# A change to a kernel

A Trainium2 kernel in raw Bass. Each change is traced through the code before it is run; then its result is given, and at the end why.

## The inputs

From the reference program:

~~~python
D_MODEL = 1024
BATCH = 1
SEQ = 256
DEPTH = 1
DEC_BATCH = 8
DEC_SEQ = 1
PAST_LEN = 2048
PAGE_SIZE = 128
DN_HEADS = 8
DN_DK = 128
DN_DV = 128
DN_KEY = DN_HEADS * DN_DK
DN_VAL = DN_HEADS * DN_DV
QKV_DIM = 2 * DN_KEY + DN_VAL
SHORT_CONV = 4
CHUNK = 64
CONF_DIM = D_MODEL
CONF_CONV = 31
N_EXPERTS = 32
TOP_K = 4
D_FF = D_MODEL
SWIGLU_LIMIT = 7.0
SWIGLU_ALPHA = 1.702
MOE_BLOCK = 64
NORM_EPS = 1e-6
IN_SPLITS = (QKV_DIM, QKV_DIM + DN_VAL, QKV_DIM + DN_VAL + DN_HEADS, QKV_DIM + DN_VAL + 2 * DN_HEADS,
             QKV_DIM + DN_VAL + 2 * DN_HEADS + 2 * CONF_DIM)
IN_DIM = QKV_DIM + DN_VAL + 2 * DN_HEADS + 2 * CONF_DIM + 2 * D_MODEL
kernel_name = 'hybrid_gdn_conformer_moe_decoder_step'
_drawn_inputs = setup_inputs
def setup_inputs(seed: int = 0) -> dict:
    key = jax.random.key(seed)
    ks = iter(jax.random.split(key, 40))
    def nrm(shape, s):
        return jax.random.normal(next(ks), shape, jnp.float32) * s
    def gain(shape):
        return 1.0 + nrm(shape, 0.05)
    D = D_MODEL
    return {
        'x_prompt': nrm((BATCH, SEQ, D), 1.0),
        'x_sample': nrm((DEC_BATCH, DEC_SEQ, D), 1.0),
        'c_prompt': nrm((BATCH, D), 1.0),
        'c_sample': nrm((DEC_BATCH, D), 1.0),
        'state_dn': nrm((DEPTH, DEC_BATCH, DN_HEADS, DN_DK, DN_DV), 0.1),
        'state_qkv_conv': nrm((DEPTH, DEC_BATCH, SHORT_CONV - 1, QKV_DIM), 1.0),
        'state_glu_conv': nrm((DEPTH, DEC_BATCH, CONF_CONV - 1, CONF_DIM), 0.5),
        'w_ada': nrm((DEPTH, D, 6 * D), 0.5 * D ** -0.5),
        'b_ada': nrm((DEPTH, 6 * D), 0.02),
        'g_pre_mix': gain((DEPTH, D)),
        'g_post_mix': gain((DEPTH, D)),
        'g_pre_ffn': gain((DEPTH, D)),
        'g_post_ffn': gain((DEPTH, D)),
        'w_in': nrm((DEPTH, D, IN_DIM), D ** -0.5),
        'w_qkv_conv': nrm((DEPTH, SHORT_CONV, QKV_DIM), SHORT_CONV ** -0.5),
        'a_log': jnp.log(jax.random.uniform(next(ks), (DEPTH, DN_HEADS), jnp.float32, 1.0, 16.0)),
        'dt_bias': nrm((DEPTH, DN_HEADS), 0.1),
        'g_dn_norm': gain((DEPTH, DN_DV)),
        'w_dw_conv': nrm((DEPTH, CONF_CONV, CONF_DIM), CONF_CONV ** -0.5),
        'b_dw_conv': nrm((DEPTH, CONF_DIM), 0.02),
        'g_ln_conv': gain((DEPTH, CONF_DIM)),
        'b_ln_conv': nrm((DEPTH, CONF_DIM), 0.02),
        'w_pw_conv': nrm((DEPTH, CONF_DIM, D), CONF_DIM ** -0.5),
        'b_pw_conv': nrm((DEPTH, D), 0.02),
        'w_out': nrm((DEPTH, D, D), D ** -0.5),
        'w_router': nrm((DEPTH, D, N_EXPERTS), D ** -0.5),
        'b_router': nrm((DEPTH, N_EXPERTS), 0.01),
        'w_gate_up': nrm((DEPTH, N_EXPERTS, D, 2 * D_FF), D ** -0.5),
        'b_gate_up': nrm((DEPTH, N_EXPERTS, 2 * D_FF), 0.02),
        'w_down': nrm((DEPTH, N_EXPERTS, D_FF, D), D_FF ** -0.5),
        'b_down': nrm((DEPTH, N_EXPERTS, D), 0.02),
    }
def setup_inputs(seed=0):
    import zlib
    import numpy as np
    out = dict(_drawn_inputs(seed))
    spreads = {}
    factors = {'g_post_ffn': 4.042,
     'b_ln_conv': 3.699,
     'b_pw_conv': 3.78,
     'b_router': 2.749,
     'b_gate_up': 8.0,
     'b_down': 8.0}
    for name, (base, spread) in spreads.items():
        noise = np.random.default_rng([zlib.crc32(name.encode()), seed]).standard_normal(out[name].shape)
        drawn = base * np.exp(spread * noise) if base else spread * noise
        out[name] = __import__('jax').numpy.asarray(drawn.astype(out[name].dtype))
    for name, factor in factors.items():
        out[name] = (out[name] * factor).astype(out[name].dtype)
    return out
~~~

## The kernel

This version passes the check below. Parts that the changes do not touch are left out, as marked.

~~~python
import concourse.bass as bass
from concourse import mybir
from contextlib import ExitStack
F32 = mybir.dt.float32
F32R = mybir.dt.float32r
BF16 = mybir.dt.bfloat16
I32 = mybir.dt.int32
ALU = mybir.AluOpType
ACT = mybir.ActivationFunctionType
AX = mybir.AxisListType
P = 128
D = 1024
KD = D // P
NPR = 256
NDE = 8
NT = NPR + NDE
H = 8
CH = 128
NC = NPR // CH
# ... lines 20 to 22 left out
E = 32
TOPK = 4
# ... lines 25 to 31 stand in the diff
NSTG = 6
LIMIT, ALPHA = 7.0, 1.702
# ... lines 34 to 36 left out
BW = 512
CPB = BW // P
RING = 4
# ... lines 40 to 71 left out
C_ADA1, C_QKV, C_Z, C_UV, C_UG, C_GCV, C_ADA2, C_GDN, C_PW, C_OUT = 0, 16, 40, 48, 56, 64, 72, 104, 112, 120
def build(nc, A, O):
    ctx = ExitStack()
    with ctx:
        def sb(name, shape, dt=F32):
            return ctx.enter_context(nc.sbuf_tensor(name, shape, dt))
        def sem(name):
            return ctx.enter_context(nc.semaphore(name))
# ... lines 80 to 85 left out
        hT = sb("hT", [P, KD, NT])
        qT = sb("qT", [P, KD, NT])
# ... lines 88 to 90 left out
        row = sb("row", [P, 2, NT])
        cg = sb("cg", [P, 4, KD, 1 + NDE])
        phase1 = ExitStack()
        def sb(name, shape, dt=F32):
            return phase1.enter_context(nc.sbuf_tensor(name, shape, dt))
# ... lines 96 to 99 left out
        gdnT = sb("gdnT", [P, KD, NT])
        cvT = sb("cvT", [P, KD, NT])
# ... lines 102 to 112 left out
        S = sb("S", [P, H, P])
# ... lines 114 to 124 left out
        stP = plain.enter_context(nc.sbuf_tensor("stP", [P, NSTG, UW], F32))
# ... lines 126 to 128 left out
        def sb(name, shape, dt=F32):
            return moe.enter_context(nc.sbuf_tensor(name, shape, dt))
# ... lines 131 to 133 left out
        G = sb("G", [P, UW])
        nl = hT[:, :, :].rearrange("p k n -> p (k n)")[:, 0:4 * KD * CAP].rearrange(
            "p (i k n) -> p i k n", i=4, n=CAP)
        Xg = sb("Xg", [CAP, D])
# ... lines 138 to 145 stand in the diff
        top8 = sb("top8", [P, 3, 8])
        s3 = sb("s3", [P, 4, 3])
# ... lines 148 to 150 left out
        rk = sb("rk", [P, 3, NTAB])
        tg = sb("tg", [P, 3, NTAB, 2])
        rowk = sb("rowk", [P, 3, TOPK])
        rowi = sb("rowi", [P, 3, TOPK], I32)
        tabi = sb("tabi", [CAP, NTAB], I32)
        tabg = sb("tabg", [P, NTAB])
# ... lines 157 to 160 left out
        GT = cg[0:E, :, :, :].rearrange("e a k n -> e (a k n)")[:, 0:NT]
        ss = sb("ss", [P, 3, 1])
        rs = sb("rs", [P, 3, 1])
        ps = ctx.enter_context(nc.psum_tensor("ps", [P, 8, 512], F32))
        def par(name):
            return pv[:, PV[name][0]:PV[name][1]]
        def con(name):
            return cv[:, CV[name][0]:CV[name][1]]
        ident, upper = con("ident"), con("upper")
        def cxc(name):
            return cx[:, CX[name][0]:CX[name][1]]
        wflat = work[:, :, :].rearrange("p a b -> p (a b)")
# ... lines 173 to 179 left out
        dmask = qT[0:H * NDE, :, :].rearrange("p k n -> p (k n)")[:, 0:4 * 512].rearrange("p (s n) -> p s n", s=4)
        Sd = wflat.rearrange("p (n v) -> p n v", v=P)
        gu_raw = ring[:, :, :, :].rearrange("p s k n -> p (s k n)").rearrange("p (u n) -> p u n", n=UW)
        dn_raw = work[:, :, :].rearrange("p (u a) n -> p u (a n)", a=2)
        raw = lambda i: gu_raw[:, i, :] if i < GU else dn_raw[:, i - GU, :]
        gu_low = ringL[:, :, :, :].rearrange("p s k n -> p (s k n)").rearrange("p (u n) -> p u n", n=UW)
        dn_low = workL[:, :, :].rearrange("p (u a) n -> p u (a n)", a=2)
# ... lines 187 to 194 stand in the diff
        fbt = [G[:, 0:D], G[:, D:2 * D], nl.rearrange("p i k n -> p (i k n)")[:, 0:D]]
        x1t = work[:, 3:6, :]
        g2t = gu_raw.rearrange("p u n -> p (u n)")[:, 12 * D:15 * D].rearrange("p (t n) -> p t n", n=D)
        sqt = stP[:, 2, 0:D]
        in_c, in_pv, in_cv, in_x, in_mix, in_x2, in_sd = (
            sem(n) for n in ("in_c", "in_pv", "in_cv", "in_x", "in_mix", "in_x2", "in_sd"))
        ring_in = [sem(f"ring_in{i}") for i in range(RING)]
        chunk_done = sem("chunk_done")
        chunk_taken = sem("chunk_taken")
# ... lines 204 to 220 left out
        u_done = sem("u_done"); vn_ready = sem("vn_ready"); o_done = sem("o_done"); o_ready = sem("o_ready")
        s_done = sem("s_done"); s_ready = sem("s_ready")
# ... lines 223 to 228 left out
        ln_sums = sem("ln_sums"); ln_centred = sem("ln_centred"); ln_power = sem("ln_power")
        ln_norm = sem("ln_norm"); conf_ready = sem("conf_ready")
        og_sq = sem("og_sq"); og_ss = sem("og_ss"); og_root = sem("og_root")
        mg_sig = sem("mg_sig"); merged_ready = sem("merged_ready")
        m_sq = sem("m_sq"); m_ss = sem("m_ss"); m_root = sem("m_root")
# ... lines 234 to 240 stand in the diff
        rank_done = sem("rank_done"); gate_ready = sem("gate_ready"); gt_done = sem("gt_done"); gt_copied = sem("gt_copied")
        hot_ready = sem("hot_ready"); tab_done = sem("tab_done"); tab_ready = sem("tab_ready"); tab_dup = sem("tab_dup")
        novf_ready = sem("novf_ready"); rows_ready = sem("rows_ready"); bias_done = sem("bias_done"); bias_copied = sem("bias_copied")
        block_chain = sem("block_chain"); zero_out = sem("zero_out")
        hi_done = sem("hi_done"); lo_done = sem("lo_done"); unit_used = sem("unit_used")
        ga_copied = sem("ga_copied"); gd_copied = sem("gd_copied"); fold_done = sem("fold_done")
# ... lines 247 to 253 stand in the diff
        def overflow(eng, body):
            eng.wait_ge(novf_ready, 1)
            n = eng.value_load(obi[0:1, OVF:OVF + 1], min_val=0, max_val=OVF)
            with eng.Fori(0, OVF) as b:
                with eng.If(b < n):
                    body(b + E, b)
            return n
        def link(eng, chain, ins):
            chain[1] += 1
            ins.then_inc(chain[0], 1)
# ... lines 264 to 272 stand in the diff
        block = ctx.enter_context(nc.Block())
        @block.sync
        def _(sp):
            sp.dma_start(cT[:, :, :], A["cT"]).then_inc(in_c, 16)
            sp.dma_start(pv[:, :], A["pv"]).then_inc(in_pv, 16)
# ... lines 278 to 283 stand in the diff
                if j == 0:
                    sp.dma_start(hT[:, :, :], A["xT"]).then_inc(in_x, 16)
                    sp.dma_start(wba[:, :, :], A["wba"]).then_inc(in_mix, 16)
                    sp.dma_start(xD[:, :, :, :], A["qkv_state"]).then_inc(in_mix, 16)
                    sp.dma_start(uD[:, :, :, :], A["glu_state"]).then_inc(in_mix, 16)
                if j == 8:
                    sp.wait_ge(memset_done, 1)
                    sp.dma_start(A["yrows"][E * CAP:, :].rearrange("(n p) d -> p n d", p=P),
# ... lines 292 to 298 stand in the diff
            sp.dma_start(O["q_sample"], xD[:, :, :, :]).then_inc(out_st, 16)
# ... lines 300 to 303 left out
            sp.dma_start(O["s_sample"], wflat).then_inc(out_st, 16)
            sp.wait_ge(outer_done, 16)
            sp.dma_start(qT[:, :, :], A["xT"]).then_inc(in_x2, 16)
            wgu = A["gate_up"].rearrange("e (k p) n -> e p k n", p=P)
            wdn = A["down"].rearrange("e (u a p) n -> e p u a n", p=P, a=2)
            def load(e, i):
                if i < GU:
                    src, dst = wgu[e, :, i, :], raw(i)
                else:
                    src, dst = wdn[e, :, i - GU, :, :], work[:, 2 * (i - GU):2 * (i - GU) + 2, :]
                sp.dma_start(dst, src).then_inc(raw_in[i], 16)
            for i in range(GU):
# ... lines 316 to 326 stand in the diff
                for i in range(UNITS):
                    sp.wait_ge(unit_used, UNITS * blk - UNITS + i + 1)
# ... lines 329 to 332 left out
            sp.wait_ge(all_done, 1)
            for t, (t0, m) in enumerate(TILES):
                for dst, src in ((facc, "fbrows"), (g2t, "g2rows"), (x1t, "x1rows")):
                    sp.dma_start(dst[0:m, t, :], A[src][t0:t0 + m, :]).then_inc(resid_in, 16)
            for t, (t0, m) in enumerate(TILES):
                sp.wait_ge(out_ready, t + 1)
                sp.dma_start(O["y"][t0:t0 + m, :], facc[0:m, t, :]).then_inc(out_st, 16)
            sp.wait_ge(out_st, 16 * (6 + len(TILES)))
        @block.tensor
        def _(pe):
            def chunk(n, cols=NT, rhs=None):
                j = n // CPB
                if n % CPB == 0:
                    pe.wait_ge(ring_in[j % RING], 16 * (j // RING + 1))
                pe.wait_ge(chunk_taken, n if n in (C_QKV, C_GDN) else n - 1)
                rhs = hT if rhs is None else rhs
                for k in range(KD):
                    mm = pe.matmul(ps[:, n % 2, 0:cols], ring[:, j % RING, k, (n % CPB) * P:(n % CPB + 1) * P],
                                   rhs[:, k, 0:cols], start=(k == 0), stop=(k == KD - 1))
                mm.then_inc(chunk_done, 1)
# ... lines 353 to 412 left out
            for c in range(NC):
# ... lines 414 to 486 left out
                mm.then_inc(o_done, 1)
# ... lines 488 to 491 left out
            pe.wait_ge(s_ready, NC)
# ... lines 493 to 498 left out
            pe.wait_ge(o_ready, NC)
# ... lines 500 to 505 stand in the diff
            mm.then_inc(ln_sums, 1)
            pe.wait_ge(in_sd, 16)
# ... lines 508 to 517 left out
            pe.wait_ge(vn_ready, NC)
# ... lines 519 to 534 left out
            for n in range(C_OUT, NB * CPB):
                chunk(n, NT, vT)
            for i in range(2):
                pe.wait_ge(m_sq, i + 2)
                if i == 0:
                    pe.wait_ge(drow_copy, 1)
                for k in range(KD):
# ... lines 542 to 548 stand in the diff
                                   start=(k == 0), stop=(k == KD - 1))
            mm.then_inc(rl_done, 1)
            def to_rows(n, src, t0, m):
                if n >= 2:
                    pe.wait_ge(tm_copied, n - 1)
                for k in range(KD):
                    tr = pe.transpose(ps[0:m, 4 + 2 * (n % 2) + k // 4, (k % 4) * P:(k % 4 + 1) * P], src[:, k, t0:t0 + m], ident)
# ... lines 556 to 559 left out
            pe.wait_ge(in_moe, 4 * 16)
# ... lines 561 to 570 left out
            for n in range(6, 9):
                to_rows(n, hT, *TILES[n - 6])
            pe.wait_ge(gate_ready, 1)
            pe.wait_ge(tm_copied, 9)
            for t, (t0, m) in enumerate(TILES):
                mm = pe.transpose(ps[0:E, 4, t0:t0 + m], r3[0:m, 5, t, :], ident[0:m, 0:m])
            mm.then_inc(gt_done, 1)
# ... lines 578 to 595 stand in the diff
                for k in range(KD):
                    tr = pe.matmul(ps[:, 0, CAP * k:CAP * (k + 1)], Xg[:, k * P:(k + 1) * P], ident[0:CAP, 0:CAP],
                                   start=True, stop=True)
                tr.then_inc(xt_done, 1)
            def body(blk, e):
# ... lines 601 to 605 left out
                for i in range(GU):
                    pe.wait_ge(lo_done, UNITS * blk + i + 1)
# ... lines 608 to 637 left out
            pe.wait_ge(bias_copied, 3)
# ... lines 639 to 643 left out
        def _(act):
            chain = [act_chain, 0]
            def take(n):
# ... lines 647 to 653 stand in the diff
                    act.wait_ge(chunk_done, CPB * (ADA_BLOCKS[a - 1] + 1))
# ... lines 655 to 672 stand in the diff
            act.activation(ba[0:NDE, 2, :], ps[0:NDE, 3, 4 * H:6 * H], ACT.Copy).then_inc(logit_copy, 1)
            act.wait_ge(in_mix, 3 * 16)
            def silu_qkv(m):
                act.wait_ge(conv_done, m + 1)
                act.activation((qT, kT, vT)[m // KD][:, m % KD, :], qc[:, m % 4, :], ACT.Silu).then_inc(qkv_ready, 1)
            for m in range(NQKV):
                n = C_QKV + m
                take(n)
# ... lines 681 to 683 left out
                act.activation(xD[:, m, :, SC - 1], ps[:, n % 2, NPR:NT], ACT.Copy).then_inc(chunk_taken, 1)
# ... lines 685 to 696 left out
            def l2_sqrt(i):
# ... lines 698 to 700 left out
                act.activation(rt[:, i % 4, :], ps[:, 4 + i % 2, 0:NT], ACT.Sqrt,
                               bias=con("eps")[:, 1:2]).then_inc(l2_root, 1)
# ... lines 703 to 724 left out
            def fill(k):
                for _ in range(min(k, len(filler))):
                    what, n = filler.pop(0)
                    if what == "chunk":
# ... lines 729 to 731 left out
                        dst = gcvT[:, n - C_GCV, :] if n < C_ADA2 else gdnT[:, n - C_GDN, :]
# ... lines 733 to 738 left out
            for c in range(NC):
# ... lines 740 to 755 left out
                for l in range(LEVELS):
# ... lines 757 to 760 left out
                    for g in range(2):
# ... lines 762 to 766 left out
                        act.activation(bZ[:, 4 * g:4 * g + 4, :], half(2 + g), ACT.Copy).then_inc(z_copied, 1)
                    fill(1)
                fill(1)
                if c > 0:
                    act.wait_ge(w_done, c)
                    act.activation(bX[:, :, :], two(2), ACT.Copy, scale=-1.0).then_inc(w_ready, 1)
                act.wait_ge(u_done, c + 1)
                act.activation(bM[:, :, :], two(6), ACT.Copy).then_inc(vn_ready, 1)
                fill(1)
                act.wait_ge(o_done, c + 1)
                act.activation(vT[:, :, tok], two(4), ACT.Copy).then_inc(o_ready, 1)
            fill(99)
            d2 = lambda i: dcol[:, i, :, :].rearrange("p h b -> p (h b)")
            act.wait_ge(dbc_done, 1)
# ... lines 781 to 792 stand in the diff
            act.wait_ge(ln_norm, 1)
            for k in range(KD):
                ins = act.activation(cvT[:, k, :], cvT[:, k, :], ACT.Silu, scale=par("g_ln")[:, k:k + 1],
                                     bias=par("b_ln")[:, k:k + 1])
            ins.then_inc(conf_ready, 1)
            act.wait_ge(drow_done, 1)
            act.activation(drow[:, :, :], ps[0:H * NDE, 2, 192:448].rearrange("p (a n) -> p a n", a=2), ACT.Copy
                           ).then_inc(drow_copy, 1)
            act.wait_ge(delta_ready, 2)
            act.activation(kT[:, :, :], vT[:, :, :], ACT.Square).then_inc(og_sq, 1)
            for h in range(H):
                act.wait_ge(og_ss, h + 1)
                act.activation(kT[:, h, :], ps[:, 6 + h % 2, 0:NT], ACT.Sqrt, bias=con("eps")[:, 2:3]).then_inc(og_root, 1)
            for n in range(C_PW, C_OUT):
                take(n)
                act.activation(hT[:, n - C_PW, :], ps[:, n % 2, 0:NT], ACT.Identity,
                               bias=par("b_pw")[:, n - C_PW:n - C_PW + 1]).then_inc(chunk_taken, 1)
# ... lines 810 to 823 left out
            for n in range(9):
                t0, m = TILES[n % 3]
                act.wait_ge(tm_done, n + 1)
                dst = rowbuf[n % 4][0:m, :]
                if n >= 4:
                    act.wait_ge(rows_out[n % 4], 16 * (n // 4))
                b0 = 4 + 2 * (n % 2)
                act.activation(dst, ps[0:m, b0:b0 + 2, :].rearrange("p b n -> p (b n)"), ACT.Copy).then_inc(tm_copied, 1)
                act.wait_ge(tm_copied, n + 1)
                act.dma_start((A["h2rows"], A["x1rows"], A["g2rows"])[n // 3][t0:t0 + m, :], dst).then_inc(rows_out[n % 4], 16)
            act.wait_ge(gt_done, 1)
# ... lines 835 to 847 stand in the diff
            def rows_hi(blk):
                act.wait_ge(xt_done, blk + 1)
                act.activation(XS[:, :, 0:CAP], ps[:, 0, :].rearrange("p (k n) -> p k n", k=KD), ACT.Copy).then_inc(xsh_ready, 1)
            def rows_of(blk):
                act.wait_ge(unit_used, UNITS * blk + UNITS)
                act.activation(yl[:, :], ps[CAP:2 * CAP, 4:6, :].rearrange("p b n -> p (b n)"), ACT.Copy,
                               scale=gcol[CAP:2 * CAP, 0:1]).then_inc(yl_ready, 1)
            def body(blk, e):
# ... lines 856 to 859 left out
                act.wait_ge(unit_used, UNITS * blk + GU)
# ... lines 861 to 868 left out
                act.activation(AS[:, :, 0:CAP], nl[:, 2, :, :], ACT.Copy).then_inc(ash_ready, 1)
                rows_hi(blk + 1)
                hi(blk, GU + 3)
# ... lines 872 to 877 left out
                body(e, e)
# ... lines 879 to 885 stand in the diff
        @block.vector
        def _(dve):
# ... lines 888 to 904 stand in the diff
                    ins = dve.tensor_scalar(dst[:, k, 0:NPR], dst[:, k, 0:NPR], coef[:, k, 0:1], shift[:, k, 0:1],
                                            ALU.mult, ALU.add)
                return ins
            modulate(hT, cg[:, 0, :, :], adaT[:, 0, :, :]).then_inc(h_ready, 1)
# ... lines 909 to 912 left out
            for m in range(NQKV):
                n = C_QKV + m
                dve.wait_ge(chunk_taken, n + 1)
# ... lines 916 to 949 left out
            def conf_conv(n):
                for _ in range(min(n, len(taps))):
                    k, j = taps.pop(0)
                    out, src = cvT[:, k, 0:NPR], uP[:, k, j:j + NPR]
                    if j == 0:
                        dve.wait_ge(u_ready, k + 1)
                        ins = dve.tensor_scalar(out, src, wd[:, k, 0:1], par("b_dw")[:, k:k + 1], ALU.mult, ALU.add)
                    else:
                        dve.wait_ge(dve_chain, last[k])
                        ins = dve.scalar_tensor_tensor(out=out, in0=src, scalar=wd[:, k, j:j + 1], in1=out,
# ... lines 960 to 973 left out
            for i, src in ((0, 4), (1, 0)):
                ins = dve.tensor_tensor(bc8[:, i, :, :], ident[0:NDE, 0:NDE].unsqueeze(1).to_broadcast([NDE, H, NDE]),
# ... lines 976 to 981 left out
            for c in range(NC):
# ... lines 983 to 996 left out
                for h in range(H):
                    ins = dve.scalar_tensor_tensor(out=bA[:, h, :], in0=two(4)[:, h, :], scalar=tk[:, 0, c, h:h + 1],
# ... lines 999 to 1034 left out
                else:
                    dve.wait_ge(s_ready, c)
                    for h in range(H):
                        ins = dve.scalar_tensor_tensor(out=S[:, h, :], in0=S[:, h, :], scalar=gl[:, 0, h:h + 1],
                                                       in1=two(2)[:, h, :], op0=ALU.mult, op1=ALU.add)
                    ins.then_inc(s_ready, 1)
            conf_conv(len(taps))
            dve.wait_ge(chunk_done, C_GDN)
            for k in range(KD):
                dve.wait_ge(u_ready, k + 1)
                lk(dve.tensor_tensor(ctap[:, k % 2, :, :], uD[:, k, :, :], wd[:, k:k + 1, :].to_broadcast([P, NDE, CC]), ALU.mult))
                dve.tensor_reduce(dcv[:, k, :], ctap[:, k % 2, :, :], AX.X, ALU.add).then_inc(dcv_done, 1)
            dve.wait_ge(dcv_done, KD)
            dve.tensor_tensor(cvT[:, :, NPR:NT], dcv[:, :, :], par("b_dw").unsqueeze(2).to_broadcast([P, KD, NDE]),
# ... lines 1049 to 1055 stand in the diff
            dve.tensor_tensor(cvT[:, :, :], cvT[:, :, :], allrow, ALU.mult).then_inc(ln_norm, 1)
            dve.wait_ge(sk_done, 1)
# ... lines 1058 to 1100 left out
            for k in range(KD):
                ins = dve.scalar_tensor_tensor(out=qT[:, k, 0:NPR], in0=kT[:, k, 0:NPR], scalar=cg[:, 1, k, 0:1],
# ... lines 1103 to 1110 left out
            for k in range(KD):
                ins = dve.tensor_scalar(hT[:, k, 0:NPR], hT[:, k, 0:NPR], cg[:, 2, k, 0:1], adaT[:, 3, k, 0:1],
                                        ALU.mult, ALU.add)
            ins.then_inc(h2_ready, 1)
            R = lambda i: r3[:, i, :, :]
# ... lines 1116 to 1130 left out
            def running(dst, src):
                for t in range(3):
                    ins = dve.tensor_tensor_scan(r3[:, dst, t, :], ones[:, 0:E], r3[:, src, t, :], 0.0, ALU.mult, ALU.add)
# ... lines 1134 to 1144 left out
            dve.tensor_copy(hT[:, :, 0:NPR], cg[:, 3, :, 0:1].to_broadcast([P, KD, NPR])).then_inc(gt_spread, 1)
            lk(running(6, 3))
            dve.wait_ge(rl_exp, 1)
            lk(dve.tensor_tensor(R(4), R(4), R(3), ALU.mult))
            lk(dve.tensor_reduce(s3[:, 2, :], R(4), AX.X, ALU.add))
            lk(dve.tensor_scalar(s3[:, 2, :], s3[:, 2, :], 0.5, None, ALU.max))
            lk(dve.reciprocal(s3[:, 3, :], s3[:, 2, :]))
            dve.tensor_tensor(R(5), R(4), b3(s3[:, 3, :]), ALU.mult).then_inc(gate_ready, 1)
            dve.wait_ge(gate_ready, 1)
            dve.wait_ge(rank_done, 1)
# ... lines 1155 to 1160 stand in the diff
                lk(dve.scalar_tensor_tensor(out=eb[:, 0, :], in0=cnt, scalar=float(CAP * m), in1=eb[:, 0, :],
                                            op0=ALU.is_gt, op1=ALU.add))
            lk(dve.tensor_tensor_scan(eb[:, 1, :], ones[:, 0:E], eb[:, 0, :], 0.0, ALU.mult, ALU.add))
            lk(dve.tensor_tensor(eb[:, 2, :], eb[:, 1, :], eb[:, 0, :], ALU.subtract))
            blocks = cxc("blocks")
            bb = lambda a: a.unsqueeze(2).to_broadcast([P, OVF, E])
            be = lambda a: a.unsqueeze(1).to_broadcast([P, OVF, E])
# ... lines 1168 to 1170 left out
            lk(dve.tensor_tensor(prod, wsel, be(cxc("experts")), ALU.mult))
# ... lines 1172 to 1174 left out
            dve.tensor_copy(obi[:, 0:OVF], ob[:, 0, :])
# ... lines 1176 to 1201 stand in the diff
            b1 = lambda a: a.unsqueeze(1).to_broadcast([P, 3, E])
            lk(dve.tensor_scalar(R(8), R(7), float(CAP), None, ALU.is_ge))
            lk(dve.tensor_tensor(R(8), R(8), b1(eb[:, 3, :]), ALU.mult))
            lk(dve.tensor_tensor(R(8), R(8), b1(eb[:, 4, :]), ALU.add))
            lk(dve.tensor_tensor(R(8), R(8), R(7), ALU.add))
            lk(dve.tensor_tensor(R(8), R(8), R(3), ALU.mult))
            for k in range(TOPK):
# ... lines 1209 to 1229 left out
            def body(blk, e):
# ... lines 1231 to 1249 left out
                bias = lambda a: bcol[:, a * KD:(a + 1) * KD].unsqueeze(2).to_broadcast([P, KD, CAP])
# ... lines 1251 to 1269 left out
                lo(blk, GU + 3)
# ... lines 1271 to 1275 left out
                body(e, e)
# ... lines 1277 to 1294 stand in the diff
            pool.memset(ba[:, :, :], 0.0)
# ... lines 1296 to 1298 left out
            pool.wait_ge(in_x, 16)
            pool.tensor_tensor(qT[:, :, :], hT[:, :, :], hT[:, :, :], ALU.mult).then_inc(m_sq, 1)
            pool.wait_ge(in_cv, 16)
            chain = [pool_chain, 0]
# ... lines 1303 to 1389 left out
            pool.wait_ge(all_done, 1)
            pool.wait_ge(y_out, (n + E) * 16)
            pool.tensor_tensor(idxw[:, 1:2], idxc[0:1, :], idxc[0:1, :], ALU.add)
            for t, (t0, m) in enumerate(TILES):
                for k in range(TOPK):
# ... lines 1395 to 1400 stand in the diff
    i, j = np.arange(P)[:, None], np.arange(P)[None, :]
# ... lines 1402 to 1407 left out
    put("eps", np.array([[D * EPS, EPS, P * EPS, EPS]]) + 0 * i)
# ... lines 1409 to 1453 left out
def kernel(**inputs):
# ... lines 1455 to 1460 left out
    ins, outs = {}, {}
    for n, a in arrays.items():
        ins[n] = nc.dram_tensor(n + "_dram", a.shape, _mybir.dt.from_np(a.dtype), kind="ExternalInput").ap()
    for n, shape in SCRATCH.items():
        ins[n] = nc.dram_tensor(n + "_dram", shape, _mybir.dt.float32, kind="Internal").ap()
    for n, shape in OUTS.items():
        outs[n] = nc.dram_tensor(n + "_dram", shape, _mybir.dt.float32, kind="ExternalOutput").ap()
# ... lines 1468 to 1479 left out
~~~

## The check

Each version is built for the chip and then run in the instruction-level simulator with its race detector on. The run must end, and the outputs must be finite and agree with the reference within bounds. A version can fail by a data race, a semaphore race, a deadlock, NaN or inf, wrong values, a read of memory that it has not written, or a refusal by the build. The simulator fills memory that was never written with NaN and refuses most reads of bytes that still belong to an earlier tile.

## Change 1, to the kernel above

~~~diff
--- before.py
+++ after.py
@@ -25,7 +25,8 @@
 CAP = 64
 OVF = NT * TOPK // CAP
 NBLK = E + OVF
-NTAB = NBLK + 1
+GRP = 10
+NTAB = NBLK + 2
 UNITS = 12
 GU = 8
 UW = 2048
@@ -138,8 +139,8 @@
         qflat = qT[:, :, :].rearrange("p k n -> p (k n)")
         yl = qflat[0:CAP, 0:D]
         yb = qflat[0:CAP, D:2 * D]
+        wr = sb("wr", [P, KD, E])
         cx = sb("cx", [P, NCX])
-        wr = sb("wr", [P, KD, E])
         btab = sb("btab", [P, E * 2 * KD])
         bdn = sb("bdn", [E, D])
         r3 = sb("r3", [P, 12, 3, E])
@@ -187,8 +188,8 @@
         low = lambda i: gu_low[:, i, :] if i < GU else dn_low[:, i - GU, :]
         yg = gu_raw.rearrange("p u n -> p (u n)").rearrange("p (t k n) -> p t k n", k=TOPK, n=D)
         facc = work[:, 0:3, :]
-        selb = stP[:, 0:2, :].rearrange("p a n -> p (a n)")[:, 0:3 * 7 * CAP].rearrange(
-            "p (t e n) -> p t e n", t=3, e=7)
+        selb = [stP[:, i, 0:3 * GRP * CAP].rearrange("p (t e n) -> p t e n", t=3, e=GRP)
+                for i in range(2)]
         prod = stP[:, 3, :][:, 0:OVF * E].rearrange("p (b e) -> p b e", b=OVF)
         wsel = stP[:, 4, :][:, 0:OVF * E].rearrange("p (b e) -> p b e", b=OVF)
         rowbuf = [stP[:, a, i * D:(i + 1) * D] for a in (5, 2) for i in range(2)]
@@ -234,7 +235,8 @@
         x1_ready = sem("x1_ready")
         h2_ready = sem("h2_ready"); gt_spread = sem("gt_spread")
         in_moe = sem("in_moe")
-        raw_in = ring_in + [sem(f"raw_in{i}") for i in range(RING, UNITS)]
+        on_ring = lambda i: i < GU and i % 2 == 0
+        raw_in = [ring_in[i // 2] if on_ring(i) else sem(f"raw_in{i}") for i in range(UNITS)]
         RING_END = 16 * NB // RING
         tm_done = sem("tm_done"); tm_copied = sem("tm_copied"); rows_out = [sem(f"rows_out{i}") for i in range(4)]; fb_out = sem("fb_out")
         rl_done = sem("rl_done"); rl_ready = sem("rl_ready"); rl_exp = sem("rl_exp"); sel_ready = sem("sel_ready")
@@ -247,7 +249,7 @@
         t1_ready = sem("t1_ready"); sg_ready = sem("sg_ready"); act_ready = sem("act_ready"); ash_ready = sem("ash_ready")
         as_ready = sem("as_ready"); xt_done = sem("xt_done"); xsh_ready = sem("xsh_ready"); xs_ready = sem("xs_ready")
         idx_ready = sem("idx_ready"); xg_in = sem("xg_in"); yl_ready = sem("yl_ready"); y_ready = sem("y_ready"); y_out = sem("y_out")
-        all_done = sem("all_done"); tail_in = [sem(f"tail_in{t}") for t in range(3)]; f_ready = sem("f_ready")
+        all_done = sem("all_done"); tail_in = [sem(f"tail_in{t}") for t in range(3)]; f_ready = [sem("f_ready0")] * 2 + [sem("f_ready2")]
         resid_in = sem("resid_in")
         f_sq = sem("f_sq"); out_ready = sem("out_ready")
         TILES = ((0, P), (P, P), (NPR, NDE))
@@ -264,9 +266,17 @@
             eng.wait_ge(chain[0], chain[1])
         ADA_BLOCKS = [j for j, (name, c0) in enumerate(BLOCKS) if name == "ada"]
         FILL = ([("chunk", n) for n in range(C_GCV, C_ADA2)] + [("ada", a) for a in range(4, 13)]
-                + [("chunk", n) for n in range(C_GDN, C_PW)])
+                + [("chunk", n) for n in range(C_GDN, C_GDN + CPB)])
         wd = par("w_dw").rearrange("p (k j) -> p k j", j=CC)
         CONV_DVE, CONV_POOL = ((0, 1, 2), (3, 4, 5)), slice(6, 8)
+        def add_experts(eng, chain, t):
+            m = TILES[t][1]
+            f = facc[0:m, t, :]
+            eng.wait_ge(tail_in[t], 16 * TOPK)
+            eng.wait_ge(resid_in, 9 * 16)
+            for k in range(TOPK - 1):
+                link(eng, chain, eng.tensor_tensor(f, f, yg[0:m, t, k, :], ALU.add))
+            eng.tensor_tensor(f, f, yg[0:m, t, TOPK - 1, :], ALU.add).then_inc(f_ready[t], 1)
         bank = lambda b: ps[:, b, :]
         half = lambda b: ps[:, b, :].rearrange("p (h n) -> p h n", h=4)
         two = lambda b: ps[:, b:b + 2, :].rearrange("p b (h n) -> p (b h) n", h=4)
@@ -278,6 +288,9 @@
             sp.dma_start(cv[:, :], A["cv"]).then_inc(in_cv, 16)
             w = {n: A[n].rearrange("(k p) n -> p k n", p=P) for n in ("ada", "in", "pw", "out")}
             for j, (name, c0) in enumerate(BLOCKS):
+                if j == C_PW // CPB - 1 + RING:
+                    sp.wait_ge(s_ready, NC)
+                    sp.dma_start(wflat, A["sdn"]).then_inc(in_sd, 16)
                 if j >= RING:
                     sp.wait_ge(chunk_done, CPB * (j - RING + 1))
                 sp.dma_start(ring[:, j % RING, :, :], w[name][:, :, c0:c0 + BW]).then_inc(ring_in[j % RING], 16)
@@ -292,7 +305,6 @@
                                  S[:, :, :].rearrange("p h n -> p (h n)").unsqueeze(1).to_broadcast([P, OVF * CAP // P, D])
                                  ).then_inc(zero_out, 16)
             sp.wait_ge(s_ready, NC)
-            sp.dma_start(wflat, A["sdn"]).then_inc(in_sd, 16)
             sp.dma_start(O["s_prompt"], S[:, :, :]).then_inc(out_st, 16)
             sp.wait_ge(conv_done, NQKV)
             sp.dma_start(O["q_prompt"], q3[:, :, :]).then_inc(out_st, 16)
@@ -316,11 +328,12 @@
                 sp.wait_ge(chunk_done, CPB * (NB - RING + i // 2 + 1))
                 load(0, i)
             sp.wait_ge(out_st, 6 * 16)
-            sp.dma_start(cx[:, :], A["cx"]).then_inc(in_moe, 16)
+            sp.dma_start(wr[:, :, :], A["wr"]).then_inc(in_moe, 16)
             for i in range(GU, UNITS):
                 load(0, i)
+            sp.wait_ge(in_moe, 16)
             sp.wait_ge(h2_ready, 1)
-            sp.dma_start(wr[:, :, :], A["wr"]).then_inc(in_moe, 16)
+            sp.dma_start(cx[:, :], A["cx"]).then_inc(in_moe, 16)
             sp.dma_start(btab[:, :], A["btab"]).then_inc(in_moe, 16)
             sp.dma_start(bdn[:, :], A["bdn"]).then_inc(in_moe, 16)
             def body(blk, e):
@@ -500,6 +513,8 @@
             for k in range(KD):
                 mm = pe.matmul(ps[:, 4, 0:NT], ones[:, :], cvT[:, k, :], start=(k == 0), stop=(k == KD - 1))
             mm.then_inc(ln_sums, 1)
+            for n in range(C_GDN + CPB, C_PW):
+                chunk(n)
             pe.wait_ge(ln_power, 1)
             for k in range(KD):
                 mm = pe.matmul(ps[:, 5, 0:NT], ones[:, :], qT[:, k, :], start=(k == 0), stop=(k == KD - 1))
@@ -542,7 +557,7 @@
                     mm = pe.matmul(ps[:, 2, 0:NT], ones[:, :], gcvT[:, k, :], start=(k == 0), stop=(k == KD - 1))
                 mm.then_inc(m_ss, 1)
             pe.wait_ge(h2_ready, 1)
-            pe.wait_ge(in_moe, 4 * 16)
+            pe.wait_ge(in_moe, 16)
             for t, (t0, m) in enumerate(TILES):
                 for k in range(KD):
                     mm = pe.matmul(ps[0:m, 3, E * t:E * (t + 1)], hT[:, k, t0:t0 + m], wr[:, k, :],
@@ -578,18 +593,19 @@
             pe.wait_ge(gt_copied, 1)
             pe.wait_ge(in_moe, 4 * 16)
             for t, (t0, m) in enumerate(TILES):
-                if t > 0:
-                    pe.wait_ge(bias_copied, t)
+                if t > 1:
+                    pe.wait_ge(bias_copied, t - 1)
                 for n in range(2):
-                    mm = pe.matmul(ps[0:m, 4 + n, :], GT[:, t0:t0 + m], bdn[:, n * 512:(n + 1) * 512], start=True, stop=True)
+                    mm = pe.matmul(ps[0:m, 4 + 2 * (t % 2) + n, :], GT[:, t0:t0 + m], bdn[:, n * 512:(n + 1) * 512], start=True, stop=True)
                 mm.then_inc(bias_done, 1)
-            for g in range(NTAB // 7):
-                for t, (t0, m) in enumerate(TILES):
-                    pe.wait_ge(hot_ready, 3 * g + t + 1)
-                for e in range(7):
+            for g in range(NTAB // GRP):
+                pe.wait_ge(hot_ready, g + 1)
+                for e in range(0, GRP, 2):
+                    b = GRP * g + e
                     for t, (t0, m) in enumerate(TILES):
-                        mm = pe.matmul(ps[0:CAP, 3, 2 * (7 * g + e):2 * (7 * g + e) + 2], selb[0:m, t, e, :],
-                                       tg[0:m, t, 7 * g + e, :], start=(t == 0), stop=(t == 2))
+                        mm = pe.matmul(ps[:, 3, 2 * b:2 * b + 4],
+                                       selb[g % 2][0:m, t, e:e + 2, :].rearrange("p e n -> p (e n)"),
+                                       tg[0:m, t, b:b + 2, :].rearrange("p e a -> p (e a)"), start=(t == 0), stop=(t == 2))
                 mm.then_inc(tab_done, 1)
             def rows_in(blk):
                 pe.wait_ge(xg_in, 16 * blk + 16)
@@ -647,7 +663,6 @@
                 act.wait_ge(chunk_done, n + 1)
             act.wait_ge(in_c, 16)
             act.activation(cT[:, :, :], cT[:, :, :], ACT.Silu).then_inc(c_silu, 1)
-            act.wait_ge(in_pv, 16)
             def rows(a):
                 act.wait_ge(ada_rows, a + 1)
                 if a >= 1:
@@ -655,18 +670,20 @@
                 act.activation(arow[:, :], ps[0:1 + NDE, a % 2, :], ACT.Copy).then_inc(ada_copied, 1)
             def columns(a):
                 take(CPB * ADA_BLOCKS[a] + CPB - 1)
+                if a == 0:
+                    act.wait_ge(in_pv, 16)
                 for i in range(CPB):
                     n = CPB * a + i
                     act.activation(adaT[:, n // KD, n % KD, :], ps[:, a % 2, (1 + NDE) * i:(1 + NDE) * (i + 1)],
                                    ACT.Identity, bias=par("b_ada")[:, n:n + 1]).then_inc(chunk_taken, 1)
+            act.wait_ge(m_ss, 1)
+            act.wait_ge(in_cv, 16)
+            act.activation(row[:, 0, :], ps[:, 2, 0:NT], ACT.Sqrt, bias=con("eps")[:, 0:1]).then_inc(m_root, 1)
             for a in range(4):
                 if a > 0:
                     columns(a - 1)
                 rows(a)
             columns(3)
-            act.wait_ge(m_ss, 1)
-            act.wait_ge(in_cv, 16)
-            act.activation(row[:, 0, :], ps[:, 2, 0:NT], ACT.Sqrt, bias=con("eps")[:, 0:1]).then_inc(m_root, 1)
             act.wait_ge(logit_done, 1)
             act.wait_ge(memset_done, 1)
             act.activation(ba[:, 0:2, :], ps[:, 3, 0:4 * H].rearrange("p (t n) -> p t n", t=2), ACT.Copy)
@@ -781,12 +798,16 @@
             act.activation(d2(1), ps[:, 2, 0:64], ACT.Exp)
             act.activation(dcol[:, 2:4, :, :].rearrange("p a h b -> p (a h b)"), ps[:, 2, 64:192], ACT.Copy
                            ).then_inc(dbc_copy, 1)
+            for n in range(C_GDN + CPB, C_PW):
+                take(n)
+                act.activation(gdnT[:, n - C_GDN, :], ps[:, n % 2, 0:NT], ACT.Copy).then_inc(chunk_taken, 1)
+                if n == C_GDN + CPB:
+                    act.wait_ge(ln_centred, 1)
+                    act.wait_ge(o_done, NC)
+                    act.activation(qT[:, :, :], cvT[:, :, :], ACT.Square).then_inc(ln_power, 1)
             act.wait_ge(chunk_taken, C_PW)
             act.activation(gdnT[:, :, :], gdnT[:, :, :], ACT.Sigmoid).then_inc(mg_sig, 1)
             act.activation(gcvT[:, :, :], gcvT[:, :, :], ACT.Sigmoid).then_inc(mg_sig, 1)
-            act.wait_ge(ln_centred, 1)
-            act.wait_ge(o_done, NC)
-            act.activation(qT[:, :, :], cvT[:, :, :], ACT.Square).then_inc(ln_power, 1)
             act.wait_ge(ln_sums, 2)
             act.activation(row[:, 0, :], ps[:, 5, 0:NT], ACT.Sqrt, scale=1.0 / D, bias=con("eps")[:, 3:4]
                            ).then_inc(ln_power, 1)
@@ -835,13 +856,14 @@
             act.activation(GT[:, :], ps[0:E, 4, 0:NT], ACT.Copy).then_inc(gt_copied, 1)
             for t, (t0, m) in enumerate(TILES):
                 act.wait_ge(bias_done, t + 1)
-                act.activation(fbt[t][0:m, :], ps[0:m, 4:6, :].rearrange("p b n -> p (b n)"), ACT.Copy).then_inc(bias_copied, 1)
+                b0 = 4 + 2 * (t % 2)
+                act.activation(fbt[t][0:m, :], ps[0:m, b0:b0 + 2, :].rearrange("p b n -> p (b n)"), ACT.Copy).then_inc(bias_copied, 1)
                 act.wait_ge(bias_copied, t + 1)
                 act.dma_start(A["fbrows"][t0:t0 + m, :], fbt[t][0:m, :]).then_inc(fb_out, 16)
             act.wait_ge(tab_ready, 1)
             act.activation(tabg[CAP:2 * CAP, :], tabg[0:CAP, :], ACT.Copy).then_inc(tab_dup, 1)
             def hi(blk, i):
-                act.wait_ge(raw_in[i], 16 * blk + 16 + (RING_END if i < RING else 0))
+                act.wait_ge(raw_in[i], 16 * blk + 16 + (RING_END if on_ring(i) else 0))
                 if not (isinstance(blk, int) and i < NSTG):
                     act.wait_ge(unit_used, UNITS * blk + i - NSTG + 1)
                 act.activation(stH[:, i % NSTG, :], raw(i), ACT.Copy).then_inc(hi_done, 1)
@@ -879,7 +901,7 @@
             n = overflow(act, body)
             rows_of(n + (E - 1))
             for t, (t0, m) in enumerate(TILES):
-                act.wait_ge(f_ready, t + 1)
+                act.wait_ge(f_ready[t], 1 + t % 2)
                 act.activation(sqt[0:m, :], facc[0:m, t, :], ACT.Square, accum_out=ss[0:m, t, :]).then_inc(f_sq, 1)
                 act.wait_ge(f_sq, 2 * t + 1)
                 act.activation(rs[0:m, t, :], ss[0:m, t, :], ACT.Sqrt, bias=con("eps")[0:m, 0:1]).then_inc(f_sq, 1)
@@ -888,17 +910,18 @@
             chain = [dve_chain, 0]
             lk = lambda ins: link(dve, chain, ins)
             dve.wait_ge(in_pv, 16)
+            allrow = row[:, 1:2, :].to_broadcast([P, KD, NT])
+            dve.wait_ge(m_root, 1)
+            lk(dve.reciprocal(row[:, 1, :], row[:, 0, :]))
+            dve.wait_ge(in_x, 16)
+            dve.wait_ge(m_sq, 1)
+            lk(dve.tensor_tensor(hT[:, :, :], hT[:, :, :], allrow, ALU.mult))
             dve.wait_ge(chunk_taken, C_QKV)
             lk(dve.scalar_tensor_tensor(out=cg[:, 0, :, :], in0=adaT[:, 1, :, :], scalar=1.0,
                                         in1=par("g_pre_mix").unsqueeze(2).to_broadcast([P, KD, 1 + NDE]),
                                         op0=ALU.add, op1=ALU.mult))
             lk(dve.tensor_scalar(cg[:, 0, :, :], cg[:, 0, :, :], float(D) ** 0.5, None, ALU.mult))
-            dve.wait_ge(m_root, 1)
-            lk(dve.reciprocal(row[:, 1, :], row[:, 0, :]))
-            dve.wait_ge(in_x, 16)
-            dve.wait_ge(m_sq, 1)
             def modulate(dst, coef, shift):
-                lk(dve.tensor_tensor(dst[:, :, :], dst[:, :, :], row[:, 1:2, :].to_broadcast([P, KD, NT]), ALU.mult))
                 lk(dve.tensor_tensor(dst[:, :, NPR:NT], dst[:, :, NPR:NT], coef[:, :, 1:], ALU.mult))
                 lk(dve.tensor_tensor(dst[:, :, NPR:NT], dst[:, :, NPR:NT], shift[:, :, 1:], ALU.add))
                 for k in range(KD):
@@ -1049,7 +1072,6 @@
                               ALU.add).then_inc(conf_done, 1)
             dve.wait_ge(ln_sums, 1)
             lk(dve.tensor_scalar(row[:, 1, :], ps[:, 4, 0:NT], 1.0 / D, None, ALU.mult))
-            allrow = row[:, 1:2, :].to_broadcast([P, KD, NT])
             dve.tensor_tensor(cvT[:, :, :], cvT[:, :, :], allrow, ALU.subtract).then_inc(ln_centred, 1)
             dve.wait_ge(ln_power, 2)
             lk(dve.reciprocal(row[:, 1, :], row[:, 0, :]))
@@ -1155,6 +1177,19 @@
             lk(dve.tensor_scalar(R(7), ps[:, 2, 0:3 * E].rearrange("p (t e) -> p t e", t=3), 1.0, None, ALU.add))
             lk(dve.tensor_tensor(R(7), R(7), R(3), ALU.mult))
             lk(dve.tensor_scalar(R(7), R(7), -1.0, None, ALU.add))
+            lk(dve.tensor_copy(rk[:, :, 0:E], R(7)))
+            lk(dve.tensor_copy(tg[:, :, 0:E, 1], R(5)))
+            lk(dve.tensor_copy(tg[:, :, :, 0], cxc("tokid").unsqueeze(2).to_broadcast([P, 3, NTAB])))
+            def hot(g):
+                if g > 1:
+                    dve.wait_ge(tab_done, g - 1)
+                for t in range(3):
+                    ins = dve.tensor_tensor(selb[g % 2][:, t, :, :], cxc("iota").unsqueeze(1).to_broadcast([P, GRP, CAP]),
+                                            rk[:, t, GRP * g:GRP * g + GRP].unsqueeze(2).to_broadcast([P, GRP, CAP]),
+                                            ALU.is_equal)
+                ins.then_inc(hot_ready, 1)
+            for g in range(E // GRP):
+                hot(g)
             cnt = ps[:, 2, 3 * E:4 * E]
             lk(dve.tensor_scalar(eb[:, 0, :], cnt, float(CAP), None, ALU.is_gt))
             for m in range(2, -(-NT // CAP)):
@@ -1176,26 +1211,21 @@
             dve.tensor_copy(obi[:, OVF:OVF + 1], eb[:, 1, E - 1:E]).then_inc(novf_ready, 1)
             lk(dve.tensor_tensor(ob[:, 2, :], blocks, ob[:, 1, :], ALU.subtract))
             lk(dve.tensor_scalar(ob[:, 2, :], ob[:, 2, :], float(CAP), float(CAP), ALU.mult, ALU.add))
-            lk(dve.tensor_copy(rk[:, :, 0:E], R(7)))
-            lk(dve.tensor_copy(tg[:, :, 0:E, 1], R(5)))
-            lk(dve.tensor_copy(tg[:, :, :, 0], cxc("tokid").unsqueeze(2).to_broadcast([P, 3, NTAB])))
             for t in range(3):
                 lk(dve.tensor_tensor(prod, wsel, be(r3[:, 7, t, :]), ALU.mult))
                 lk(dve.tensor_reduce(rk[:, t, E:NBLK], prod, AX.X, ALU.add))
                 lk(dve.tensor_tensor(rk[:, t, E:NBLK], rk[:, t, E:NBLK], ob[:, 2, :], ALU.subtract))
                 lk(dve.tensor_tensor(prod, wsel, be(r3[:, 5, t, :]), ALU.mult))
                 lk(dve.tensor_reduce(tg[:, t, E:NBLK, 1], prod, AX.X, ALU.add))
-            for g in range(NTAB // 7):
-                for t in range(3):
-                    if g > 0:
-                        dve.wait_ge(tab_done, g)
-                    dve.tensor_tensor(selb[:, t, :, :], cxc("iota").unsqueeze(1).to_broadcast([P, 7, CAP]),
-                                      rk[:, t, 7 * g:7 * g + 7].unsqueeze(2).to_broadcast([P, 7, CAP]),
-                                      ALU.is_equal).then_inc(hot_ready, 1)
-            dve.wait_ge(tab_done, NTAB // 7)
-            tab = ps[0:CAP, 3, 0:2 * NTAB].rearrange("p (e a) -> p e a", a=2)
-            dve.tensor_copy(tabi[:, :], tab[:, :, 0])
-            dve.tensor_copy(tabg[0:CAP, :], tab[:, :, 1]).then_inc(tab_ready, 1)
+            for g in range(E // GRP, NTAB // GRP):
+                hot(g)
+            dve.wait_ge(tab_done, NTAB // GRP)
+            for i in range(2):
+                tab = ps[CAP * i:CAP * (i + 1), 3, 0:2 * NTAB].rearrange("p (e b a) -> p e b a", b=2, a=2)
+                pair = lambda a: a.rearrange("p (e b) -> p e b", b=2)[:, :, i]
+                dve.tensor_copy(pair(tabi[:, :]), tab[:, :, i, 0])
+                ins = dve.tensor_copy(pair(tabg[0:CAP, :]), tab[:, :, i, 1])
+            ins.then_inc(tab_ready, 1)
             lk(dve.tensor_scalar(eb[:, 3, :], eb[:, 2, :], float(CAP), float(CAP * (E - 1)), ALU.mult, ALU.add))
             lk(dve.tensor_scalar(eb[:, 4, :], cxc("experts"), float(CAP), None, ALU.mult))
             lk(dve.tensor_tensor(eb[:, 3, :], eb[:, 3, :], eb[:, 4, :], ALU.subtract))
@@ -1277,18 +1307,17 @@
             n = overflow(dve, lambda blk, b: body(blk, dve.value_load(obi[0:1, bass.ds(b, 1)], min_val=0, max_val=E - 1)))
             rows_of(n + (E - 1))
             dve.memset(s3[0:1, 0, 0:1], 0.0).then_inc(all_done, 1)
-            for t, (t0, m) in enumerate(TILES):
-                dve.wait_ge(tail_in[t], 16 * TOPK)
-                dve.wait_ge(resid_in, 9 * 16)
+            def finish(t):
+                m = TILES[t][1]
                 f = facc[0:m, t, :]
-                lk(dve.tensor_tensor(f, f, yg[0:m, t, 0, :], ALU.add))
-                for k in range(1, TOPK - 1):
-                    lk(dve.tensor_tensor(f, f, yg[0:m, t, k, :], ALU.add))
-                dve.tensor_tensor(f, f, yg[0:m, t, TOPK - 1, :], ALU.add).then_inc(f_ready, 1)
                 dve.wait_ge(f_sq, 2 * t + 2)
                 lk(dve.reciprocal(rs[0:m, t, :], rs[0:m, t, :]))
                 lk(dve.scalar_tensor_tensor(out=f, in0=f, scalar=rs[0:m, t, :], in1=g2t[0:m, t, :], op0=ALU.mult, op1=ALU.mult))
                 dve.tensor_tensor(f, f, x1t[0:m, t, :], ALU.add).then_inc(out_ready, 1)
+            for t in range(2):
+                add_experts(dve, chain, t)
+            for t in range(3):
+                finish(t)
         @block.gpsimd
         def _(pool):
             pool.memset(ones[:, :], 1.0)
@@ -1395,6 +1424,7 @@
                     pool.indirect_dma_start(out=yg[0:m, t, k, :], out_offset=None, in_=A["yrows"],
                                             in_offset=bass.IndirectOffsetOnAxis(ap=rowi[0:m, t, k:k + 1], axis=0)
                                             ).then_inc(tail_in[t], 16)
+            add_experts(pool, chain, 2)
 def consts():
     import numpy as np
     c = np.zeros((P, NCV), np.float32)
~~~

### Trace

**Step 1. The hunks, in order.**
- `GRP = 10`, `NTAB = NBLK + 2`: OVF = 264*4//64 = 16, NBLK = 48, NTAB = 50; widens `rk`, `tg`, `tabi`, `tabg`.
- `wr` is allocated before `cx`, so the two swap places.
- `selb` becomes two buffers, `stP[:,0]` and `stP[:,1]`.
- `raw_in`: ring semaphores move to units 0, 2, 4, 6.
- `f_ready` becomes a list of two semaphores.
- `FILL` stops at chunk 107; `add_experts` is new.
- SP: `sdn` load moves to j = 31; `wr` loads first, `cx` after `h2_ready`.
- PE: chunks 108 to 111 follow the first `ln_sums`; router waits `in_moe` 16; bias alternates banks 4-5 and 6-7; table matmuls go in pairs to bank 3.
- ACT: `in_pv` wait and first Sqrt move; chunks 108 to 111 taken late; bias banks, `hi`, `f_ready` waits follow.
- DVE: normalisation of `hT` moves early; hot masks partly early; table unpack in two halves; tail split, with tile 2 on Pool.

**Step 2. Ring semaphores.** A ring slot holds 8*512 = 4096 floats, two units of 2048, so unit i lies in slot i//2, and `ring_in[i // 2]` is that slot's own semaphore. NB = 128/4 = 32, and RING_END = 128. Unit 6 in block 0 waits 144 on `ring_in[3]`: eight ring loads plus its own load. Unit 1 has its own semaphore and waits 16. `on_ring(i)` is used both in building the list and in `hi`, so the counts match. Each load follows `chunk_done` for its slot, and that slot's last chunk had waited for its ring load, so no two DMAs on one semaphore overlap there.

**Step 3. First Sqrt and the early normalisation.** ACT now runs `act.wait_ge(m_ss, 1)` before `rows(0)`. Could PE be waiting for ACT at that time? `m_sq` comes from Pool after `in_x`, which SP issues at j = 0, so the operand does not need the ada columns. PE's place for the first `m_ss` matmul is in lines 353 to 412, left out; if it came after the ada rows, a cycle would follow. The printed lines do not show that. On DVE, `hT` is overwritten only after `m_sq` 1 (Pool's read is finished) and `in_x`; `row[:, 1, :]` is closed by `lk`. `adaT` still waits `chunk_taken` 16. `par` on ACT is first read in `columns(0)`, behind the moved `in_pv` wait; on DVE the wait stays first.

**Step 4. The `sdn` load.** C_PW//CPB - 1 + RING = 28 - 1 + 4 = 31, the last block. SP stops on `s_ready` 2 there. Can the scan need block 31 or a later DMA? Before that, j = 30 waits `chunk_done` 108, and chunks 104 to 107 are in FILL, so it is met by the fillers. Block 27 is loaded at j = 27. Nothing in the printed scan needs block 31. PE's `in_sd` wait comes after chunk 111, which needs only block 27. The old order also had `chunk_done` 112 before the write of `work`. The last s update follows the o matmuls in PE order, and ACT's remaining scan copy goes from PSUM to `vT`. Other views of `work` are in lines 173 to 179, left out.

**Step 5. Late gdn chunks.** PE: `ln_sums` 1, chunk 108 (waits `chunk_taken` 107), 109 (108), 110 (109), 111 (110), then `ln_power` 1. ACT: takes 108, waits `ln_centred`, squares into `qT`, takes 109 to 111. `ln_centred` needs only `ln_sums` 1, already issued, and DVE's earlier wait is `chunk_done` 104. Chunk 111 waits for ACT's take of 109, which follows the Square; the Square waits on nothing from PE after 108. There is no cycle. `hT` is first overwritten at chunk 112's take, after PE has finished 111. `mg_sig` waits `chunk_taken` 112. Whether sample-phase lines 508 to 517 touch banks 0 and 1 is not printed.

**Step 6. Router inputs.** `wr` alone raises `in_moe` to 16, because SP waits for it before issuing the other three, so PE's 16 cannot be met by another load. `wr` is written before `h2_ready`, at the old place of `cx`, which was also written before it. All 128 chunks are done by then (`chunk_done` up to 128 for units 6 and 7), so operands of the out projection are dead. If `wr` (256 floats) is longer than `cx`, its tail reaches bytes formerly written later; NCX and the overlay are left out. Does DVE read `cx` too early? `tokid` and `iota` follow `rank_done`; the printed `pe.wait_ge(in_moe, 4 * 16)` stands after the first row transposes, and the rank matmul presumably falls in the omitted lines after it. The omitted DVE lines are not guessed at.

**Step 7. Hot masks and table.** `3 * GRP * CAP` = 1920 of 2048 floats, so each buffer fits, clear of `stP` 2 to 5. E//10 = 3: `hot` 0, 1, 2 cover blocks 0 to 29, all below E, and `rk`, `tg` for them are written through `lk`. `hot(2)` waits `tab_done` 1, `hot(3)` 2, `hot(4)` 3: each buffer's previous reader. PE group g waits `hot_ready` g+1, one increment per group on its last instruction. PE reaches group 0 after `gate_ready` and the bias copies, both independent of `novf_ready`, so DVE's wait inside `hot(2)` closes. Groups 3 and 4 cover 30 to 49. DVE's later writes to `tg` start at column 32, while PE reads at most 29 before `hot(3)`. Columns 48 and 49 need initialising; column 48 already did, and that code is not printed.

**Step 8. Table matmul.** Stationary is [m, 128], moving [m, 4], output `ps[:, 3, 2b:2b+4]`. For b = 0, rows 0-63 select block 0 (columns 0, 1) and rows 64-127 block 1 (columns 2, 3). The last is b = 48, columns 96 to 99. DVE reads `tab[:, :, i, a]` with 25 pairs, the diagonal parts. Groups are sequential in bank 3; the Trainium skill's PSUM page says `first_mm` clears the bank's bits, not its data, so finished columns keep their values. DVE reads after `tab_done` 5.

**Step 9. Bias banks.** Tile 0 uses 4-5, tile 1 uses 6-7, tile 2 uses 4-5 after `bias_copied` 1. PE had waited `tm_copied` 9 and `gt_copied`, so all four banks are free. ACT's `b0` agrees.

**Step 10. Tail.** ACT waits f_ready0 ≥ 1, f_ready0 ≥ 2, f_ready2 ≥ 1. DVE issues two increments in order, Pool one. `finish(t)` waits `f_sq` 2t+2, so DVE touches tile 2 only after Pool's sum and ACT's Square. Pool's operands are SBUF on partitions 0 to 7, so no PSUM and no cross-core read. Its waits cover both DMA sources, and the adds are linked. Whether Pool's omitted loop body also uses `chain` is not visible.

**Step 11. Weighing.** No fault follows from the printed lines. The riskiest new access is the early write of `selb` while PE reads the other buffer, closed by `dve.wait_ge(tab_done, g - 1)`. The remaining doubt lies in the unseen place of the first `m_ss` on PE (deadlock) and the bytes under `wr` (a race). The forecast is a pass.

Verdict before the run: it passes the check (chance of passing: 77 in 100).

### Result

The version passed the check.

## Why change 1 passed

A near version failed with a semaphore race:

~~~text
SemaphoreRace: PE (I-2101) waits for semaphore $110 ring_in3 >= 128, which can be met by SP (I-122) (incremented it to 128) and also by SP (I-142) (incremented it to 144): on hardware the wait may pass after either.
~~~

From that version to this one:

~~~diff
--- before.py
+++ after.py
@@ -236,5 +236,6 @@
         h2_ready = sem("h2_ready"); gt_spread = sem("gt_spread")
         in_moe = sem("in_moe")
-        raw_in = ring_in + [sem(f"raw_in{i}") for i in range(RING, UNITS)]
+        on_ring = lambda i: i < GU and i % 2 == 0
+        raw_in = [ring_in[i // 2] if on_ring(i) else sem(f"raw_in{i}") for i in range(UNITS)]
         RING_END = 16 * NB // RING
         tm_done = sem("tm_done"); tm_copied = sem("tm_copied"); rows_out = [sem(f"rows_out{i}") for i in range(4)]; fb_out = sem("fb_out")
@@ -863,5 +864,5 @@
             act.activation(tabg[CAP:2 * CAP, :], tabg[0:CAP, :], ACT.Copy).then_inc(tab_dup, 1)
             def hi(blk, i):
-                act.wait_ge(raw_in[i], 16 * blk + 16 + (RING_END if i < RING else 0))
+                act.wait_ge(raw_in[i], 16 * blk + 16 + (RING_END if on_ring(i) else 0))
                 if not (isinstance(blk, int) and i < NSTG):
                     act.wait_ge(unit_used, UNITS * blk + i - NSTG + 1)
~~~

The easiest break was sharing ring semaphores between the last weight blocks and the first expert units. Block 31 raises `ring_in[3]` to 128; PE waits for that at chunk 124.

In the near version `ring_in + [...]` gave unit 3 `ring_in[3]`, though unit 3 lies in slot 1. Its load waits only `CPB * (NB - RING + i // 2 + 1)` = 120, so nothing puts the increment to 144 after PE's wait or after the increment to 128 that the wait counts. The message names 128 and 144.

Now `ring_in[i // 2] if on_ring(i)` gives `ring_in[3]` to unit 6, whose load waits 4*(28+3+1) = 128. Chunk 127 follows PE's wait, so the wait is over first. `on_ring(i)` in `hi` keeps ACT's count at 144.

The same pairing stood in the kernel before the change. What likely protected it: `sdn` was issued after block 31 and PE waits `in_sd` before those chunks; the change reverses that order. This holds only if the checker takes the full count of `sdn` in `in_sd` as showing that block 31's load, earlier on the same queue, has landed too.

The rule behind the message is that a load's increment which a wait does not count must be ordered after the wait, or after the loads' increments that the wait counts. The Trainium skill's DMA page gives the hazard: two DMAs in flight on one semaphore can fill the count early. Chip behaviour: not run.

The trace in hindsight. The forecast was right. Step 2 decided it: slot i//2 owns the semaphore, and that slot's last chunk has waited for its ring load before the unit's load is issued. The recounts (128, 144, 108, and 1920 of 2048 floats) agree with the code.



Step 4 treated the `sdn` move only for deadlock and the bytes of `work`; it did not see that the move likely removed an order on `ring_in[3]`. Steps 3, 4, 5, 6, 7 and 10 rested partly on left-out lines and said so. The pass settles for the simulator the doubts about the place of the first `m_ss`, the bytes under `wr`, column 49 and Pool's `chain`.

To carry over. When a change moves a DMA that a consumer waits on, or reuses a ring semaphore for a later load, check that each load raising the shared semaphore is ordered after the last wait for its earlier value, or after the increments that this wait counts.
